# A change to a kernel

A Trainium2 kernel in raw Bass. Each change is traced through the code before it is run; then its result is given, and at the end why.

## The inputs

From the reference program:

~~~python
D_MODEL = 1024
BATCH = 1
SEQ = 256
DEPTH = 2
N_META = 16
N_A = DEPTH // 2
N_B = DEPTH - N_A
N_HEADS = 8
HEAD_DIM = D_MODEL // N_HEADS
D_FF = 2816
CONV_WIDTH = 3
BLOCK = 128
PAD = (-N_META) % BLOCK
LN_EPS = 1e-5
DEEPNORM_ALPHA = (2 * DEPTH) ** 0.25
DEEPNORM_BETA = (8 * DEPTH) ** -0.25
NEG_INF = -1e30
DEPTH_2 = 1
PAD_2 = BLOCK - N_META
EPS = 1e-6
NEG = -1e30
SSD_INNER = 2 * D_MODEL
SSD_HEADDIM = 64
SSD_HEADS = SSD_INNER // SSD_HEADDIM
SSD_GROUPS = 4
SSD_HPG = SSD_HEADS // SSD_GROUPS
SSD_STATE = 128
SSD_CONV = 4
SSD_XBC = SSD_INNER + 2 * SSD_GROUPS * SSD_STATE
ATT_HEADS = 16
ATT_KV_HEADS = 2
ATT_HEADDIM = 64
ATT_GQ = ATT_HEADS // ATT_KV_HEADS
WINDOW = 128
ATT_Q = ATT_HEADS * ATT_HEADDIM
ATT_KV = ATT_KV_HEADS * ATT_HEADDIM
REL_BUCKETS = 32
REL_MAX_DIST = 128
FFN_CONV = 3
N_BRANCH = 2
IN_WIDTHS = (SSD_INNER, SSD_XBC, SSD_HEADS, ATT_Q, ATT_KV, ATT_KV, D_MODEL, D_MODEL)
_drawn_inputs = setup_inputs
def setup_inputs(seed=0):
    out = dict(first_inputs(seed))
    for name, value in second_inputs(seed + 1).items():
        if name != "x":
            out[name + "_2"] = value
    return out
def setup_inputs(seed=0):
    import zlib
    import numpy as np
    out = dict(_drawn_inputs(seed))
    spreads = {}
    factors = {'ssd_conv_b_2': 7.92, 'attn_sinks_2': 8.0, 'gate_b_2': 2.719, 'ffn_conv_b_2': 8.0}
    for name, (base, spread) in spreads.items():
        noise = np.random.default_rng([zlib.crc32(name.encode()), seed]).standard_normal(out[name].shape)
        drawn = base * np.exp(spread * noise) if base else spread * noise
        out[name] = __import__('jax').numpy.asarray(drawn.astype(out[name].dtype))
    for name, factor in factors.items():
        out[name] = (out[name] * factor).astype(out[name].dtype)
    return out
~~~

## The kernel

This version passes the check below. Parts that the changes do not touch are left out, as marked.

~~~python
import math
from contextlib import ExitStack
import numpy as np
import concourse.bass as bass
from concourse import mybir
from concourse.alu_op_type import AluOpType as ALU
F32 = mybir.dt.float32
F32R = mybir.dt.float32r
ACT = mybir.ActivationFunctionType
AX = mybir.AxisListType
T = 272
NMETA = 16
# ... lines 13 to 19 left out
TS = 14
NV = T - TS
# ... lines 22 to 24 left out
NEX = 144 + NV
# ... lines 26 to 38 left out
    both = np.concatenate([dm, db])
# ... lines 40 to 63 left out
        self.after = 0
    def place(self, m):
        return (self.b0, 256 * m) if self.joint else (self.b0 + m, 0)
class Plan:
# ... lines 68 to 73 left out
        self.bank = {}
    def queue(self, n):
        self.pending += n
# ... lines 77 to 112 left out
    def group(self, name, src, nk, c0, nch, free, parts=None, queue=0, bank=None):
# ... lines 114 to 141 left out
        self.pending += queue
        G.after = self.advance(1)
# ... lines 144 to 159 left out
def idle(n):
    for _ in range(n):
        yield
# ... lines 163 to 166 left out
def build(nc, A, out, scratch, ctx):
    def sb(stack, name, shape, dt=F32):
        return stack.enter_context(nc.sbuf_tensor(name, shape, dt))
    def sem(name):
        return ctx.enter_context(nc.semaphore(name))
# ... lines 172 to 182 left out
    mean1, mean5 = sb(ctx, "mean1", [128, 128]), sb(ctx, "mean5", [128, 128])
    cm, tri = sb(ctx, "cm", [128, T]), sb(ctx, "tri", [128, 432])
    RS, LNV, cc = sb(ctx, "RS", [128, T]), sb(ctx, "LNV", [128, T]), sb(ctx, "cc", [128, 4])
    PS = [ctx.enter_context(nc.psum_tensor(f"ps{i}", [128, 512], F32)) for i in range(8)]
# ... lines 187 to 199 left out
    KXH, KXL = sb(b1, "KXH", [128, KD, T], F32R), sb(b1, "KXL", [128, KD, T], F32R)
# ... lines 201 to 214 left out
    with ExitStack() as st:
        WFS = sb(st, "WFS", [128, 8 * 40 + 88], F32R)
# ... lines 217 to 222 left out
    CB = [xf[:, 0:528], xf[:, 528:1056]]
    Z8, L8 = xf[0:8, 1056:1328], xf[0:8, 1328:1600]
    WS = STRIP + MSTRIP
    XM, SMK = rf[0:16, 0:1024], rf[0:16, 1024:1024 + WS]
    HOT = SQ[0:32, :, :].rearrange("p a c -> p (a c)")[:, 0:WS]
    GC = CB[1][:, 256:256 + T]
    ffn_memory(2)
    class Softmax:
        def __init__(self, st, name):
            self.SS = [sb(st, f"{name}SS{i}", [128, 432]) for i in range(2)]
            self.P = [sb(st, f"{name}P{i}", [128, 432]) for i in range(3)]
            self.PT0, self.PT1, self.PT2 = (sb(st, f"{name}PT{i}", [128, n]) for i, n in enumerate((T, 256, 128)))
            self.MX, self.NM, self.SM, self.RC = ([sb(st, f"{name}{x}{i}", [128, 3]) for i in range(2)]
                                                  for x in ("MX", "NM", "SM", "RC"))
    with ExitStack() as st:
        OH, OL = sb(st, "OH", [128, KD, T], F32R), sb(st, "OL", [128, KD, T], F32R)
        QF, KF_, VF = ([sb(st, f"{x}F{i}", [128, 2, T]) for i in range(2)] for x in "QKV")
        VM = [sb(st, f"VM{i}", [128, 3, 128]) for i in range(4)]
        fa = Softmax(st, "fa")
        ZR = sb(st, "ZR", [8, 128], F32R)
    fg.close()
    ffn_memory(3)
    b1.close()
    b2 = ExitStack()
    ma = ExitStack()
    GA = sb(ma, "GA", [128, KD, NV])
    with ExitStack() as st:
        ZS = sb(st, "ZS", [128, 16, NV])
    YH = sb(ma, "YH", [128, 16, NV], F32R)
    CSS, TWO = sb(ma, "CSS", [128, NV], F32R), sb(ma, "TWO", [128, 32], F32R)
    DTT, NCT, PCT = sb(ma, "DTT", [128, 3, 32]), sb(ma, "NCT", [16, 32]), sb(ma, "PCT", [128, 2, 32])
    DTB, AN, DC, DC2 = sb(ma, "DTB", [32, 1]), sb(ma, "AN", [128, 32]), sb(ma, "DC", [128, 16]), sb(ma, "DC2", [128, 32])
    EX2 = sb(ma, "E16", [16, 512])
# ... lines 256 to 261 stand in the diff
        SNK, B2 = sb(st, "SNK", [128, 16]), sb(st, "B2", [128, 16, 272])
        B1, B0 = sb(st, "B1", [128, 16, 16]), sb(st, "B0", [16, 16, 16])
        QR = [sb(st, f"QR{i}", [128, T]) for i in range(8)]
        KK = [sb(st, f"KK{g}", [128, T]) for g in range(2)]
        VV, VN = sb(st, "VV", [128, T]), sb(st, "VN", [128, 3, 128])
        SP = [sb(st, f"SP{i}", [128, 2, 432]) for i in range(2)]
        PT0, PT1, PT2 = (sb(st, f"swPT{i}", [128, 2, n]) for i, n in enumerate((T, 256, 128)))
        MX, NM, SM, RC, ES = (sb(st, f"sw{x}", [128, 2, 3]) for x in ("MX", "NM", "SM", "RC", "ES"))
        NSK = sb(st, "NSK", [128, 16])
    with ExitStack() as st:
        YB = sb(st, "YB", [128, 16, NV])
    YL = sb(ma, "YL", [128, 16, NV], F32R)
    with ExitStack() as st:
        BC = sb(st, "BC", [128, 8, T])
    with ExitStack() as st:
        GS = sb(st, "GS", [128, 8, T])[:, :, 0:NV]
        CBM = sb(st, "CBM", [128, 4, NEX + 16])
        CY = [sb(st, f"CY{i}", [128, 2, T]) for i in range(4)]
        XDT = [sb(st, f"XDT{i}", [128, 3, 128]) for i in range(2)]
        EX = [sb(st, f"EX{i}", [128, 2, NEX]) for i in range(2)]
        TH = [sb(st, f"TH{i}", [128, 2, T]) for i in range(2)]
        SY, VS = sb(st, "SY", [128, 4, NV]), sb(st, "VS", [128, 4, NV])
        SQ3 = SY
    ma.close()
    NO = T - NMETA
    with ExitStack() as st:
        UT2 = sb(st, "UT2", [128, KD, T])
        FH, FL = sb(st, "FH", [128, KF, NO], F32R), sb(st, "FL", [128, KF, NO], F32R)
        with ExitStack() as st2:
            OT, WB, SQJ, FS = (sb(st2, n, w) for n, w in (("OT", [128, 2, D]), ("WB", [128, D]), ("SQJ", [128, 512]),
                                                         ("FS", [128, 8])))
        XFH, XFL = sb(st, "XFH", [128, KD, NV], F32R), sb(st, "XFL", [128, KD, NV], F32R)
        UP = [sb(st, f"UP{i}", [128, 2, NO]) for i in range(2)]
        GT = [sb(st, f"GT{i}", [128, 2, NO]) for i in range(2)]
# ... lines 296 to 327 left out
    s_cb1, s_cbm, s_xt2, s_xd = sem("cb1"), sem("cbm"), sem("xt2"), sem("xd")
    s_eb, s_er, s_ee, s_em, s_y, s_yb, s_yz = (sem(n) for n in ("eb", "er", "ee", "em", "y", "yb", "yz"))
    s_bd, s_b2, s_d2, s_r2, s_x2, s_m2x = (sem(n) for n in ("bd", "b2", "d2", "r2", "x2", "m2x"))
    s_gsq, s_gadd, s_gsum, s_gn, s_yh, s_yl = (sem(n) for n in ("gsq", "gadd", "gsum", "gn", "yh", "yl"))
    s_vs, s_gl, s_gr = sem("vs"), sem("gl"), sem("gr")
# ... lines 333 to 365 left out
    P = Plan()
# ... lines 367 to 369 left out
        P.ring = (0, 2, 4)
# ... lines 371 to 378 left out
        P.ring = (0, 2)
    def plan_norm(i, more=0):
        assert not P.pending
        P.queue(19 + more)
        P.run(("ln", i), 1)
        P.rate, P.credit = 4, 0.01
    def plan_root(i):
        assert P.pending in (10, 47, 19), P.pending
        P.run(("rs", i), 1)
        P.rate, P.credit = 3, 0.0
    P.credit = -6.0
    P.queue(12)
    plan_ffn(0, A["ffn1_wg"][0], A["ffn1_wu"][0], A["ffn1_wd"][0])
    plan_norm(0)
    P.ring = (0, 2, 4)
# ... lines 394 to 405 left out
    P.queue(50)
# ... lines 407 to 412 left out
    P.rate = 24
    plan_kv(0)
    P.drain("kv0")
    P.rate = 6
    for j in range(4):
# ... lines 418 to 422 left out
        P.queue(pipeline_steps(2 * j, 8) + pipeline_steps(2 * j + 1, 8))
    P.queue(sum(pipeline_steps(h, 8) for h in (8, 9, 10)))
    P.run("o", 2)
    P.rate, P.credit = 4.3, 0.0
# ... lines 427 to 429 left out
    P.rate, P.credit = 4, 0.0
# ... lines 431 to 433 left out
    P.bank[4], P.bank[5] = (s_s2, 8), (s_s1, 8)
    plan_ffn(3, A["ffn2_wg"][1], A["ffn2_wu"][1], A["ffn2_wd"][1])
    P.queue(1)
    P.run("ln5", 1)
    P.ring = (0, 2, 4)
    P.group("kv2", W_IN, KD, K0, 2, two(s_cr, 24))
    P.group("dt", W_IN, KD, DT0, 1, [(s_cr, 27)])
    P.queue(1)
    P.drain("rs6")
    P.queue(19)
    P.rate, P.credit = 4.2, 0.0
    for j in range(4):
        P.group(("q2", j), W_IN, KD, Q0 + 256 * j, 2, two(s_cr, 27 + 2 * j))
    P.ring = (0, 2)
    swa_free = P.bank[4], P.bank[5]
    P.queue(6 * 9 + 1)
    P.rate = 5.8
    for j in range(8):
        P.group(("z", j), W_IN, KD, Z0 + 256 * j, 2, two(s_z2, 2 * j))
    for j in range(2):
        P.group(("ga", j), W_IN, KD, GA0 + 256 * j, 2, two(s_gk, 2 * j))
    P.drain("swa")
    P.queue(16)
    P.rate, P.pool = 6, (1, 3)
    for j in range(4):
        P.group(("ya", j), A["w_attn_branch_2"][0], KD, 256 * j, 2, two(s_ga, 2 * j))
    P.drain("ya")
    P.rate = 2
    for j in range(4):
        P.group(("bc", j), W_IN, KD, X_0 + 2048 + 256 * j, 2, two(s_ctap, 6 * j + 4), queue=1)
    P.queue(5)
    def ssd_steps(c):
        return 2 + 2 * (c % 2 == 0 and c < 14) + (c > 6) + (c > 13)
    P.credit, P.rate, P.pool = -1.0, 8, (2,)
    for j in range(8):
        P.group(("xs", j), W_IN, KD, X_0 + 256 * j, 2, two(s_ctap, 6 * (4 + j) + 4))
        if j == 0:
            P.drain("cb")
            P.credit, P.rate = -3.0, 9
            P.queue(2)
        else:
# ... lines 475 to 481 stand in the diff
        if j:
            P.rate = 3.7
    for j in (2, 3):
        P.group(("ga", j), W_IN, KD, GA0 + 256 * j, 2, two(s_gk, 2 * j))
    P.drain("gn")
    P.rate, P.pool = 2, (2,)
    for j in range(4):
        P.group(("ys", j), A["w_ssd_branch_2"][0], 16, 256 * j, 2, two(s_m1, 2 * j))
    for j in range(4):
        P.group(("out2", j), A["w_out_2"][0], KD, 256 * j, 2, two(s_h2, 2 * j), queue=1)
    P.drain("out2")
    P.queue(1)
    P.rate, P.credit = 1.7, 0.0
    P.ring, P.pool = (0, 2, 4), ()
    for j in range(11):
        P.group(("fg", j), A["w_ffn_in_2"][0], KD, FF + 256 * j, 2, two(s_ft, 8 * j + 2))
        P.group(("fu", j), A["w_ffn_in_2"][0], KD, 256 * j, 2, two(s_ft, 8 * j + 6))
    assert not P.pending
    fd_pair = P.ring[(P.pair + 1) % 3]
    fd_bank, fd_free = (6, 7, fd_pair, fd_pair + 1), (P.bank[fd_pair], P.bank[fd_pair + 1])
    for j in range(KF // 2):
        P.rows(("fd", j), A["w_ffn_out_2"][0], 2 * j, KF)
    fd_acc = P.n_acc
    units, groups, at = P.units, P.groups, P.at
    x_0 = Xs(XH, XL, s_xh, s_xl, 0, 0, T)
    x_conv, x_f1 = Xs(XHW, XLW, s_xh, s_xl, 8, 0, T + 2), Xs(XHW, XLW, s_xh, s_xl, 16, 0, T + 2)
    x_kv, x_f2 = Xs(KXH, KXL, s_xh, s_xl, 32, 0, T), Xs(XHW, XLW, s_xh, s_xl, 24, NMETA, T + 2)
    x_q, x_f3 = Xs(XH, XL, s_xh, s_xl, 40, NMETA, T), Xs(XHW, XLW, s_xh, s_xl, 48, NMETA, T + 2)
    x_mixu = Xs(UH, UL, s_xh, s_xl, 56, 0, T)
    x_mix, x_mixs = Xs(XH, XL, s_xh, s_xl, 64, 0, T), Xs(XH, XL, s_xh, s_xl, 64, TS, T)
    x_out, x_ff = Xs(XH, XL, s_xh, s_xl, 72, TS, T), Xs(XH, XL, s_xh, s_xl, 88, TS, T)
    x_ffu = Xs(XFH, XFL, s_xh, s_xl, 80, 0, NV)
    var_done = (1, 2, 3, 4, 5, 13)
    x_hid = [Xs(HH[f], HL[f], s_hh, s_hl, 22 * f, n0, T) for f, n0 in enumerate((0, 0, NMETA, NMETA))]
    x_ch, x_o = Xs(CH, CL, s_ch, s_cl, 0, 0, T), Xs(OH, OL, s_oh, s_ol, 0, NMETA, T)
    x_a, x_y = Xs(AH, AL, s_ah, s_al, 0, 0, NV), Xs(YH, YL, s_yh, s_yl, 0, 0, NV)
# ... lines 518 to 625 left out
    def pe_swa(e, r):
# ... lines 627 to 660 left out
        if r:
# ... lines 662 to 664 left out
            for n, (n0, rows_, Pt) in enumerate(((0, 16, PT0), (16, 128, PT1), (144, 128, PT2))):
                for par in range(2):
                    mm = e.matmul(PS[7][64 * par:64 * par + 64, n0:T], VN[0:rows_, n, gs], Pt[0:rows_, par, :],
                                  start=n == 0, stop=n == 2)
            mm.then_inc(s_av, 1)
        yield
    def pe_swa_turn(e, r, par):
        P2 = SP[r % 2]
        e.transpose(PS[6][0:16, 0:16], P2[0:16, par, 416:432], ident[0:16, 0:16])
        e.transpose(PS[6][0:16, 16:144], P2[:, par, 272:288], ident[:])
        e.transpose(PS[6][0:16, 144:272], P2[:, par, 0:16], ident[:])
        e.transpose(PS[6][:, 272:400], P2[:, par, 144:272], ident[:]).then_inc(s_t6, 1)
    def pe_swa_scores(e, r):
        e.wait_ge(s_cr, 27 + r + 1)
        for c0, q0, q1, k1 in ((0, 144, 272, T), (272, 16, 144, 144), (416, 0, 16, 16)):
            for par in range(2):
                hh = slice(64 * par, 64 * par + 64)
                mm = e.matmul(PS[4 + par][0:q1 - q0, c0:c0 + k1], QR[r][hh, q0:q1], KK[r // 4][hh, 0:k1],
                              start=True, stop=True)
                if c0 == 416:
                    mm.then_inc(s_sc2, 1)
    def pe_ssd_y(e, c):
        if c:
            e.wait_ge(s_yb, c)
        else:
            e.wait_ge(s_m2x, 1)
        e.wait_ge(s_xd, c + 1)
        e.wait_ge(s_em, c + 1)
        for n, (rows_, x0, x1) in enumerate(((128, 144, NEX), (128, 0, 144), (16, 0, 16))):
            for par in range(2):
                h = 2 * c + par
                M = EX[c % 2][:, par, x0:x1] if n < 2 else EX2[:, 16 * h:16 * h + 16]
                mm = e.matmul(PS[7][64 * par:64 * par + 64, T - (x1 - x0):T],
                              XDT[c % 2][0:rows_, n, 64 * par:64 * par + 64], M, start=n == 0, stop=n == 2)
                if n == 2:
# ... lines 700 to 709 stand in the diff
                e.wait_ge(s_p, n_p)
                e.wait_ge(s_xl, 7)
            else:
                e.wait_ge(s_par, t)
            n = nrow[t]
            e.transpose(PS[6][:, 0:n], prow[0:n, t, :], ident[0:n, 0:n]).then_inc(s_pt, 1)
            yield
        yield from idle(8)
        yield from pe_norm(e, 0, 0)
        yield from pe_norm(e, 1, 0)
        yield from pe_norm(e, 2, 0, 9)
        for k in range(KD):
            if k == 0:
                e.wait_ge(s_wfl, 1)
            e.wait_ge(s_xh, 32 + k + 1)
            e.matmul(PS[6][:, 0:T], WFS[:, 40 * k:40 * k + 128], KXH[:, k, :], start=k == 0, stop=False)
            e.wait_ge(s_xl, 32 + k + 1)
            mm = e.matmul(PS[6][:, 0:T], WFS[:, 40 * k:40 * k + 128], KXL[:, k, :], start=False, stop=k == KD - 1)
            if k == KD - 1:
                mm.then_inc(s_lg, 1)
            yield
        yield from idle(1 + 1 + 3 + 1 + 9 + 1 + 1)
        e.wait_ge(s_cum, 10)
        for i in (1, 2):
            q0, q1 = QT[i]
            tr = e.transpose(PS[6][0:q1 - q0, 8 * i:8 * i + 8], GC[0:8, q0:q1], ident[0:8, 0:8])
        tr.then_inc(s_gt, 1)
        yield
        e.wait_ge(s_b, 48)
        e.wait_ge(s_ctt, 1)
        for k in range(KD):
            tr = e.transpose(PS[6][:, 16 * k:16 * k + 16], XM[:, k * 128:(k + 1) * 128], ident[0:16, 0:16])
        tr.then_inc(s_mt, 1)
        yield
# ... lines 744 to 771 left out
        e.matmul(CST[:, 32:64], tri[:, 128:256], DTA[:, 0, 0:32], start=True, stop=False)
        e.matmul(CST[:, 32:64], tri[:, 272:400], DTA[:, 1, 0:32], start=False, stop=True)
        e.matmul(CST[0:16, 64:96], tri[:, 256:272], DTA[:, 0, 0:32], start=True, stop=False)
        e.matmul(CST[0:16, 64:96], tri[:, 400:416], DTA[:, 1, 0:32], start=False, stop=False)
        e.matmul(CST[0:16, 64:96], tri[0:16, 416:432], DTA[0:16, 2, 0:32], start=False, stop=True)
        e.matmul(DCP[:, 0:T], DTA[:, 0, :], tri[:, 0:T], start=True, stop=False)
        e.matmul(DCP[:, 128:T], DTA[:, 1, :], tri[:, 272:416], start=False, stop=False)
        e.matmul(DCP[:, 256:T], DTA[0:16, 2, :], tri[0:16, 416:432], start=False, stop=True).then_inc(s_dT, 1)
        yield
        yield
        yield
        e.wait_ge(s_bd, 1)
        e.matmul(PS[7][0:16, :], tri[0:32, 128:144], BD[:], start=True, stop=True).then_inc(s_b2, 1)
        yield
        yield from idle(2)
        for r in range(9):
            yield from pe_swa(e, r)
        yield from idle(1 + 16 + 4)
        for g in range(4):
            b, Bm, Cm = 4 + g % 2, BC[:, g, :], BC[:, 4 + g, :]
            e.wait_ge(s_cz, 4 + g + 1)
            if g > 1:
                e.wait_ge(s_cbm, 2 * (g - 1))
            e.matmul(PS[b][:, 144:NEX], Bm[:, 0:128], Cm[:, TS:T], start=True, stop=True)
            e.matmul(PS[b][:, 0:144], Bm[:, 128:256], Cm[:, 128:272], start=True, stop=True)
            e.matmul(PS[b][0:16, NEX:NEX + 16], Bm[:, 256:272], Cm[:, 256:272], start=True, stop=True).then_inc(s_cb1, 1)
            yield
        yield
        yield from idle(2)
        for c in range(16):
            if c > 1:
                pe_ssd_y(e, c - 2)
            e.wait_ge(s_cz, 8 + c + 1)
            if c == 0:
# ... lines 806 to 813 stand in the diff
            tr.then_inc(s_xt2, 1)
            if c == 0:
                e.wait_ge(s_cbm, 8)
                e.wait_ge(s_csl, 2)
            else:
                e.wait_ge(s_er, c)
            for par in range(2):
                h = 2 * c + par
                e.matmul(PS[4 + par][:, 0:NV], TWO[:, h:h + 1].to_broadcast([128, 128]), CSS[:],
                         start=True, stop=True).then_inc(s_eb, 1)
            yield
            yield from idle(c % 2 == 0 and c < 14)
# ... lines 826 to 834 stand in the diff
        yield
        pe_ssd_y(e, 15)
# ... lines 837 to 843 stand in the diff
        yield from idle(4)
        for k in range(4):
            if k == 0:
                e.wait_ge(s_qa, 26)
            if k == 2:
                e.wait_ge(s_sq2, 8)
            mm = e.matmul(PS[6][:, 0:NV], mean1[:], SQ3[:, k, :], start=k == 0, stop=k == 3)
        mm.then_inc(s_sum, 1)
        yield
    def pe_last(e):
        e.wait_ge(s_rs, 8)
        e.wait_ge(s_yb, 16)
        e.wait_ge(s_h2, 8)
        for t in range(2):
            for half in range(2):
                if t:
                    e.wait_ge(*fd_free[half])
                for k in range(4):
                    n0 = NMETA + 128 * t
                    e.matmul(PS[fd_bank[2 * t + half]][:, 128 * k:128 * k + 128], H[:, 4 * half + k, n0:n0 + 128],
                             ident[:], is_transpose=True, start=k == 0, stop=False)
        for j in range(KF // 2):
            u = groups["fd", j].units[0]
            hi, lo = wh[u.n % NH], wl[u.n % NR]
            for t in range(2):
                for half in range(2):
                    o = PS[fd_bank[2 * t + half]][:]
                    for k in range(2):
                        kk, q = u.kg + k, 2 * half + k
                        if t == 0:
                            e.wait_ge(s_lo, u.lo[q][1])
                        if t == 0 and half == 0:
                            e.wait_ge(s_hl, 88 + kk + 1)
                        xh, xl = (x[:, kk, 128 * t:128 * t + 128] for x in (FH, FL))
                        e.matmul(o, xh, hi[:, u.cut[q]], start=False, stop=False)
                        e.matmul(o, xh, lo[:, u.cut[q]], start=False, stop=False)
                        mm = e.matmul(o, xl, hi[:, u.cut[q]], start=False, stop=u.last and k == 1)
                    if u.last:
                        mm.then_inc(s_acc, 1)
            if not u.last:
                mm.then_inc(s_unit, 1)
    def gemm(e, side, name, x, fresh=False):
        G = groups[name]
        N = x.n1 - x.n0
        for u in G.units:
# ... lines 889 to 899 left out
            for part in range(2):
                for k in range(u.g):
# ... lines 902 to 910 left out
                    for m in range(G.nch):
# ... lines 912 to 916 left out
                        mm = e.matmul(o, hi[:, k, c], xk, start=begin, stop=stop)
                        if part == 0:
                            e.matmul(o, lo[:, k, c], xk, start=False, stop=False)
                        elif end and u.last:
                            mm.then_inc(s_acc, 1)
                        elif end and m == G.nch - 1:
                            mm.then_inc(s_unit, 1)
# ... lines 924 to 997 left out
    def act_norm(e, i, n0, hi=None):
        t, r0 = col["ln_bias"]
        e.wait_ge(s_ls, 5 * i + 1)
        e.activation(XHW[:, :, T:T + 2], PV[:, t, r0 + 8 * i:r0 + 8 * i + 8].unsqueeze(2).to_broadcast([128, KD, 2]), ACT.Copy)
        for k in range(KD):
            e.wait_ge(s_cen, 5 * i + (1, 2, 3, 3, 4, 4, 5, 5)[k])
            e.activation(XH[:, k, n0:T], XC[:, k, n0:T], ACT.Copy, scale=pc("ln_gain", 8 * i + k)).then_inc(s_xh, 1)
# ... lines 1005 to 1015 left out
        if hi is not None:
            e.wait_ge(s_f, 48)
            e.wait_ge(s_wfz, 1)
            e.activation(WFA[:, :, 0:8], WF[:], ACT.Copy).then_inc(s_wfh, 1)
# ... lines 1020 to 1055 left out
    def act_mix_high(e, i):
        if 0 < i <= KD:
            e.wait_ge(s_ut, i)
            e.activation(XH[:, i - 1, :], SQ[:, (i - 1) % 4, :], ACT.Copy).then_inc(s_xh, 1)
# ... lines 1060 to 1107 left out
    def act_fa(e, h):
        if h < 8:
# ... lines 1110 to 1114 left out
            e.activation(VM[h % 4][0:16, 0, :], PS[6][0:16, 0:128], ACT.Copy).then_inc(s_vm, 1)
            e.activation(VM[h % 4][:, 1:3, :], src3(PS[6][:, 128:384], 2), ACT.Copy).then_inc(s_vm, 1)
            yield
        if 0 <= h - 3 < 8:
            g = h - 3
            e.wait_ge(s_av, g + 1)
            e.activation(OH[:, g, 16:T], PS[7][:, 16:T], ACT.Copy).then_inc(s_oh, 1)
# ... lines 1122 to 1124 left out
        if 0 <= h - 2 < 8:
# ... lines 1126 to 1129 left out
            e.activation(fa.PT0[0:16, 16:272], PS[6][0:16, 16:272], ACT.Copy).then_inc(s_p6, 1)
            e.activation(fa.PT2[:], PS[6][:, 272:400], ACT.Copy).then_inc(s_p6, 1)
# ... lines 1132 to 1138 left out
        if 0 <= h - 2 < 8:
            g = h - 2
            e.wait_ge(s_t7, g + 1)
            e.activation(fa.PT1[:], PS[7][:, 0:256], ACT.Copy).then_inc(s_p7, 1)
            yield
    def act_swa_out(e, r):
# ... lines 1145 to 1147 left out
        e.activation(AH[:, r - 1, :], PS[7][:, TS:T], ACT.Copy).then_inc(s_ah, 1)
    def act_swa_turned(e, r, par):
# ... lines 1150 to 1152 left out
        e.activation(PT0[0:16, par, :], PS[6][0:16, 0:272], ACT.Copy).then_inc(s_p6, 1)
        e.activation(PT2[:, par, :], PS[6][:, 272:400], ACT.Copy).then_inc(s_p6, 1)
    def act_swa(e, r):
        P2 = SP[r % 2]
        yield
        if r > 1:
            act_swa_out(e, r - 1)
        if r:
            act_swa_turned(e, r, 0)
        yield
        if r < 8:
            e.wait_ge(s_nm, 8 + r + 1)
            for par in range(2):
                for q in (2, 1, 0):
                    (c0, c1), n = COLS[q], 16 if q == 0 else 128
                    e.activation(P2[0:n, par, c0:c1], P2[0:n, par, c0:c1], ACT.Exp, bias=NM[0:n, par, q:q + 1],
                                 accum_out=SM[0:n, par, q:q + 1])
            e.wait_ge(s_es, r + 1)
            e.activation(ES[:], ES[:], ACT.Exp).then_inc(s_ex, 1)
        yield
        if r:
            act_swa_turned(e, r, 1)
            e.wait_ge(s_t7, 8 + r)
            e.activation(PT1[:], src3(PS[7][:, :], 2), ACT.Copy).then_inc(s_p7, 1)
        yield
        yield
        yield
    def act_conv_end(e, q):
        dst = [BC[:, 2 * q + m, :] for m in range(2)] if q < 4 else [CY[(q - 4) % 4][:, m, :] for m in range(2)]
        if q > 1:
            e.wait_ge(s_cz, 2 * (q - 2) + 2)
        for m in range(2):
            e.wait_ge(s_ctap, 6 * q + 4 + m + 1)
            e.activation(TH[q % 2][:, m, :], dst[m], ACT.Tanh, scale=0.5).then_inc(s_th, 1)
    def act_gn(e, g, step):
        if step == 0:
            e.wait_ge(s_yz, 4 * g + 4)
            if g:
                e.wait_ge(s_gsum, g)
# ... lines 1192 to 1198 stand in the diff
        e.wait_ge(s_gl, g1 - 1)
        e.activation(VS[:, g0:g1, :], VS[:, g0:g1, :], ACT.Exp, scale=-0.5).then_inc(s_gr, 1)
    def act_gn_high(e, g):
        e.wait_ge(s_gn, g + 1)
        for k in range(4 * g, 4 * g + 4):
            e.activation(YH[:, k, :], YB[:, k, :], ACT.Copy, scale=pc("ssd_norm_w_2", k)).then_inc(s_yh, 1)
    def act_steps(e):
        for t in range(4):
            n = nrow[t]
            e.wait_ge(s_pt, t + 1)
            e.activation(PV[:, t, 0:n], PS[6][:, 0:n], ACT.Copy).then_inc(s_par, 1)
            yield
        yield from idle(8)
        e.wait_ge(s_par, 4)
        yield from act_norm(e, 0, 0)
        yield from act_norm(e, 1, 0)
        yield from act_norm(e, 2, 0, KXH)
        yield from idle(8)
        e.wait_ge(s_lg, 1)
        e.activation(Z8, PS[6][32:40, 0:T], ACT.Copy).then_inc(s_zl, 1)
        yield
        e.preload_act_table_set("natural_log_exp_and_others")
        yield
        yield from act_softplus(e, Z8, 8, L8, s_sp)
        yield from idle(10)
        e.wait_ge(s_cum, 10)
        e.activation(NCF[:], GC, ACT.Copy, scale=-1.0).then_inc(s_nc, 1)
        yield
        e.wait_ge(s_nc, 1)
        e.activation(NCH[:], NCF[:], ACT.Copy).then_inc(s_nch, 1)
        yield
        e.wait_ge(s_gt, 1)
        e.activation(CTT[:, 1:3, :], src3(PS[6][:, 8:24], 2), ACT.Copy).then_inc(s_ctt, 1)
        yield
# ... lines 1233 to 1255 left out
    def act_dt(e):
# ... lines 1257 to 1260 left out
        e.activation(VN[0:16, 0, :], PS[6][0:16, 0:128], ACT.Copy).then_inc(s_vm, 1)
        e.activation(VN[:, 1:3, :], src3(PS[6][:, 128:384], 2), ACT.Copy).then_inc(s_vm, 1)
# ... lines 1263 to 1266 left out
        e.wait_ge(s_dT, 1)
        e.activation(DTT[:, 0:2, :], src3(PS[6][:, 0:64], 2), ACT.Copy, scale=0.5).then_inc(s_dtt, 1)
        e.activation(DTT[0:16, 2, :], PS[6][0:16, 64:96], ACT.Copy, scale=0.5).then_inc(s_dtt, 1)
        yield from idle(5)
        e.wait_ge(s_dT, 2)
        e.activation(CSS[:], DCP[:, TS:T], ACT.Copy).then_inc(s_csh, 1)
        e.activation(PCT[:], src3(CST[:, 0:64], 2), ACT.Copy).then_inc(s_dtt, 1)
        e.activation(NCT[:], CST[0:16, 64:96], ACT.Copy, scale=-1.0).then_inc(s_dtt, 1)
        yield
        yield
        yield
        yield
        e.wait_ge(s_d2, 1)
        e.activation(EX2[:], EX2[:], ACT.Relu, scale=-1.0).then_inc(s_r2, 1)
        e.wait_ge(s_r2, 1)
        e.activation(EX2[:], EX2[:], ACT.Exp, scale=-1.0).then_inc(s_x2, 1)
        yield
    def act_heads(e):
        for c in range(16):
            yield
            E = EX[c % 2]
            if c > 1:
                e.wait_ge(s_y, 2 * c - 2)
            for par in range(2):
                h = 2 * c + par
                e.wait_ge(s_eb, h + 1)
                e.activation(E[:, par, 0:144], PS[4 + par][:, 114:NV], ACT.Relu, scale=-1.0, bias=PCT[:, 1, h:h + 1])
                er = e.activation(E[:, par, 144:], PS[4 + par][:, 0:NV], ACT.Relu, scale=-1.0, bias=PCT[:, 0, h:h + 1])
            er.then_inc(s_er, 1)
            e.wait_ge(s_er, c + 1)
            e.activation(E[:], E[:], ACT.Exp, scale=-1.0).then_inc(s_ee, 1)
            yield
            if c % 2 == 0 and c < 14:
                act_conv_end(e, 5 + c // 2)
# ... lines 1301 to 1310 stand in the diff
        yield
        act_gn_high(e, 0)
        yield
        yield
        act_gn(e, 2, 3)
        act_gn_root(e, 2, 3)
        yield
        act_gn_high(e, 1)
        yield
        act_gn(e, 3, 0)
# ... lines 1321 to 1329 stand in the diff
        yield
        yield
        for j in range(4):
            e.wait_ge(s_h2, 2 * j + 2)
            if j > 1:
                e.wait_ge(s_qa, 24 + j - 1)
            q = slice(2 * min(j, 1), 2 * min(j, 1) + 2)
            e.activation(SQ3[:, q, :], H[:, 2 * j:2 * j + 2, TS:T], ACT.Square).then_inc(s_sq2, 1)
            yield
        yield
    def high(e, u, q):
        c = u.cut[q]
        if q == 0:
            e.wait_ge(s_raw[u.n % NR], 16 * (u.n // NR + 1))
            if u.n >= NH:
                which, count = units[u.n - NH].done
                e.wait_ge(s_acc if which == "acc" else s_unit, count)
        e.activation(wh[u.n % NH][:, c], raw[u.n % NR][:, c], ACT.Copy).then_inc(s_hi, 1)
    def splits(e, side, G, piece, upto=4):
        for u in G.units:
            ahead = units[u.n + LA] if u.n + LA < len(units) else None
            for point in range(2 * u.g):
                if point in u.split_at and ahead and u.split_at[point] < min(upto, ahead.npiece):
                    piece(e, ahead, u.split_at[point])
                if point:
                    side.run(u.steps[point - 1])
    def scalar(e):
        side = Side(act_steps(e))
        def group(name):
            splits(e, side, groups[name], high)
            return PS[groups[name].b0], groups[name]
        def take(name, dst, s, m, scale=1.0):
            G = groups[name]
            e.wait_ge(s_acc, G.acc + m + 1)
            e.activation(dst, PS[G.b0 + m][:, 0:dst.shape[-1]], ACT.Copy, scale=scale).then_inc(s, 1)
        def ffn(f, n0):
# ... lines 1366 to 1377 left out
            for j in range(11):
# ... lines 1379 to 1388 left out
                for m in range(2):
                    e.wait_ge(s_hp, 22 * f + 2 * j + m + 1)
                    e.activation(HH[f][:, 2 * j + m, n0:T], sg[:, m, n0:T], ACT.Copy).then_inc(s_hh, 1)
# ... lines 1392 to 1419 left out
        for c in range(KD):
            e.wait_ge(s_xt, c + 1)
            e.activation(XH[:, c, :], PS[4 + c % 4][:, 0:T], ACT.Copy).then_inc(s_xh, 1)
# ... lines 1423 to 1430 left out
        for j in range(4):
# ... lines 1432 to 1445 left out
            for m in range(2):
                e.wait_ge(s_cb, 2 * j + m + 1)
                e.activation(CH[:, 2 * j + m, :], Y[j % 2][:, m, :], ACT.Copy).then_inc(s_ch, 1)
# ... lines 1449 to 1493 left out
        for j in range(4):
            group(("q2", j))
            if j == 0:
                for g in range(2):
                    for par in range(2):
                        e.activation(KK[g][64 * par:64 * par + 64, :], QR[7][64 * g:64 * g + 64, :],
                                     ACT.Copy).then_inc(s_kz, 1)
            if j == 1:
                for a in range(2):
                    pp = slice(64 * a, 64 * a + 64)
                    e.activation(DC[pp, :], DC2[pp, :].rearrange("p (c a) -> p c a", a=2)[:, :, a], ACT.Copy,
# ... lines 1505 to 1539 left out
        for j in (2, 3):
            group(("ga", j))
            for m in range(2):
                take(("ga", j), TH[j - 2][:, m, 0:NV], s_gk, m)
# ... lines 1544 to 1549 left out
        for k in range(4, KD):
            t = TH[k // 2 - 2][:, k % 2, 0:NV]
            e.activation(t, t, ACT.Sigmoid, bias=pc("gate_b_2", 8 + k)).then_inc(s_gg, 1)
        for j in range(4):
            group(("ys", j))
            for m in range(2):
                e.wait_ge(s_m2, 2 * j + m + 1)
                e.activation(XH[:, 2 * j + m, TS:T], GS[:, 2 * j + m, :], ACT.Copy).then_inc(s_xh, 1)
            side.run(groups["ys", j].after)
        e.preload_act_table_set("natural_log_exp_and_others")
        for j in range(4):
            group(("out2", j))
            for m in range(2):
                e.wait_ge(s_h2, 2 * j + m + 1)
                e.activation(XFH[:, 2 * j + m, :], H[:, 2 * j + m, TS:T], ACT.Copy,
# ... lines 1565 to 1567 left out
        for j in range(11):
            group(("fg", j))
            if j == 0:
                e.wait_ge(s_sum, 2)
                act_rstd(e, PS[6][:, 0:NV], 1, NV, 7)
# ... lines 1573 to 1576 left out
            if j == 0:
                for k in range(KD):
                    e.wait_ge(s_ut, 8 + k + 1)
                    e.activation(XH[:, k, TS:T], UT2[:, k, 0:NV], ACT.Copy,
# ... lines 1581 to 1584 left out
            for m in range(2):
                e.wait_ge(s_fm, 2 * j + m + 1)
                e.activation(FH[:, 2 * j + m, :], UP[j % 2][:, m, :], ACT.Copy).then_inc(s_hh, 1)
# ... lines 1588 to 1591 left out
        for t in range(2):
# ... lines 1593 to 1608 left out
            e.activation(OT[:, t, 0:512], OT[:, t, 0:512], ACT.Copy, scale=RS[:, t:t + 1]).then_inc(s_oa, 1)
# ... lines 1610 to 1905 left out
    def dve_heads(e):
# ... lines 1907 to 1912 left out
            e.wait_ge(s_cb1, g + 1)
            e.scalar_tensor_tensor(out=CBM[:, g, 0:144], in0=PS[b][:, 0:144], scalar=0.25, in1=tri[:, 272:416],
                                   op0=ALU.mult, op1=ALU.mult)
            e.scalar_tensor_tensor(out=CBM[:, g, 144:NEX], in0=PS[b][:, 144:NEX], scalar=0.25, in1=tri[:, TS:T],
                                   op0=ALU.mult, op1=ALU.mult).then_inc(s_cbm, 1)
            e.scalar_tensor_tensor(out=CBM[0:16, g, NEX:], in0=PS[b][0:16, NEX:NEX + 16], scalar=0.25,
                                   in1=tri[0:16, 416:432], op0=ALU.mult, op1=ALU.mult).then_inc(s_cbm, 1)
            yield
        yield
        yield
        dve_conv_end(e, 4)
        yield
        for c in range(16):
            if c > 1:
                dve_ssd_y(e, c - 2)
            e.wait_ge(s_xt2, c + 1)
            if c == 0:
                e.wait_ge(s_dtt, 4)
            if c > 1:
                e.wait_ge(s_y, 2 * (c - 2) + 2)
            o = XDT[c % 2][:, 0:2, :].rearrange("p t (h d) -> p t h d", h=2)
            e.tensor_tensor(o, PS[6][:, 0:256].rearrange("p (t h d) -> p t h d", t=2, h=2),
                            DTT[:, 0:2, 2 * c:2 * c + 2].unsqueeze(3).to_broadcast([128, 2, 2, 64]), ALU.mult)
            e.tensor_tensor(XDT[c % 2][0:16, 2, :].rearrange("p (h d) -> p h d", h=2),
                            PS[6][0:16, 256:384].rearrange("p (h d) -> p h d", h=2),
                            DTT[0:16, 2, 2 * c:2 * c + 2].unsqueeze(2).to_broadcast([16, 2, 64]),
                            ALU.mult).then_inc(s_xd, 1)
            yield
            yield from idle(c % 2 == 0 and c < 14)
            yield
            if c % 2 == 0 and c < 14:
                dve_conv_end(e, 5 + c // 2)
                yield
            if c > 6:
# ... lines 1947 to 1957 stand in the diff
        dve_ssd_y(e, 15)
        yield
        dve_gn_scale(e, 1)
        yield
        dve_gn_low(e, 0)
        yield
        dve_gn_low(e, 1)
        yield
        dve_gn_add(e, 3)
        yield
# ... lines 1968 to 1976 stand in the diff
        yield
        for j in (1, 2):
            e.wait_ge(s_sq2, 4 + j + 1)
            if j == 2:
                e.wait_ge(s_qa, 25)
            e.tensor_tensor(SQ3[:, 0:2, :], SQ3[:, 0:2, :], SQ3[:, 2:4, :], ALU.add).then_inc(s_qa, 1)
            yield
        yield from idle(1 + 1)
    def dve_conv_end(e, q):
        dst = [BC[:, 2 * q + m, :] for m in range(2)] if q < 4 else [CY[(q - 4) % 4][:, m, :] for m in range(2)]
        for m in range(2):
            e.wait_ge(s_th, 2 * q + m + 1)
            e.scalar_tensor_tensor(out=dst[m], in0=TH[q % 2][:, m, :], scalar=1.0, in1=dst[m], op0=ALU.add,
                                   op1=ALU.mult).then_inc(s_cz, 1)
    def dve_gn_add(e, g):
        e.wait_ge(s_gsq, g + 1)
        e.tensor_tensor(SY[:, 0:2, :], SY[:, 0:2, :], SY[:, 2:4, :], ALU.add).then_inc(s_gadd, 1)
        e.wait_ge(s_gadd, 2 * g + 1)
        e.tensor_tensor(SY[:, 0, :], SY[:, 0, :], SY[:, 1, :], ALU.add).then_inc(s_gadd, 1)
    def dve_gn_scale(e, g):
        e.wait_ge(s_gr, max(1, g))
        s = slice(4 * g, 4 * g + 4)
        e.tensor_tensor(YB[:, s, :], YB[:, s, :], VS[:, g, :].unsqueeze(1).to_broadcast([128, 4, NV]),
                        ALU.mult).then_inc(s_gn, 1)
    def dve_gn_low(e, g):
        for k in range(4 * g, 4 * g + 4):
            e.wait_ge(s_yh, k + 1)
            e.scalar_tensor_tensor(out=YL[:, k, :], in0=YB[:, k, :], scalar=pc("ssd_norm_w_2", k),
                                   in1=YH[:, k, :].bitcast(F32), op0=ALU.mult, op1=ALU.subtract).then_inc(s_yl, 1)
    def dve_ssd_y(e, c):
        e.wait_ge(s_y, 2 * c + 2)
        if c == 0:
            e.wait_ge(s_dc, 2)
        e.scalar_tensor_tensor(out=YB[:, c, :], in0=CY[(c // 2) % 4][:, c % 2, TS:T], scalar=DC[:, c:c + 1],
# ... lines 2011 to 2018 left out
    def vector(e):
# ... lines 2020 to 2120 left out
        def ff_norm(chunks):
            for k in chunks:
                e.wait_ge(s_xh, 88 + k + 1)
                e.scalar_tensor_tensor(out=XL[:, k, TS:T], in0=UT2[:, k, 0:NV], scalar=pc("norm_ffn_w_2", k),
                                       in1=XH[:, k, TS:T].bitcast(F32), op0=ALU.mult,
                                       op1=ALU.subtract).then_inc(s_xl, 1)
        def ff_root(name):
            G = groups[name]
            for m in range(2):
                e.wait_ge(s_acc, G.acc + m + 1)
                o = PS[G.b0 + m][:, 0:NV]
                e.tensor_tensor(o, o, RS[:, 0:NV], ALU.mult).then_inc(s_fr, 1)
        e.memset(XHW[:, 7, :].bitcast(F32), 1.0).then_inc(s_const, 1)
        e.memset(mean1[:], 1.0 / 1024)
        e.memset(mean5[:], 1.0 / 512)
# ... lines 2136 to 2256 left out
        for j in range(4):
            G = group(("ya", j))
            for m in range(2):
                k = 2 * j + m
                e.wait_ge(s_acc, G.acc + m + 1)
                if k < 4:
                    e.wait_ge(s_gg, k + 1)
                    e.tensor_tensor(GA[:, k, :], GA[:, k, :], PS[G.b0 + m][:, 0:NV], ALU.mult).then_inc(s_ga, 1)
                else:
                    e.tensor_copy(GA[:, k, :], PS[G.b0 + m][:, 0:NV]).then_inc(s_ga, 1)
# ... lines 2267 to 2277 left out
        for j in range(4):
# ... lines 2279 to 2282 left out
            e.tensor_tensor(GA[:, 4 + j, :], GA[:, 4 + j, :], TH[j // 2][:, j % 2, 0:NV], ALU.mult).then_inc(s_ga, 1)
            for m in range(2):
# ... lines 2285 to 2287 left out
                e.tensor_tensor(GS[:, k, :], GS[:, k, :], PS[G.b0 + m][:, 0:NV], ALU.mult).then_inc(s_m1, 1)
# ... lines 2289 to 2311 left out
        for j in range(11):
            s = j % 2
            side.run(conv3(("fg", j), 2 * j, GT[s], 22 + 2 * j).after)
            if j == 0:
                for k in range(KD):
                    e.tensor_tensor(UT2[:, k, 0:NV], H[:, k, TS:T], RS[:, 0:NV], ALU.mult).then_inc(s_ut, 1)
# ... lines 2318 to 2340 left out
    def pool_steps(e):
# ... lines 2342 to 2356 left out
                yield
            yield from idle(2 * (0 <= h - 2 < 8) + (h < 8))
        yield from idle(19 + 1 + 1 + 19)
        for r in range(9):
            yield from idle(3)
            if r < 8:
                P2 = SP[r % 2]
                e.wait_ge(s_rc, 8 + r + 1)
                for q in (2, 1, 0):
                    (c0, c1), n = COLS[q], 16 if q == 0 else 128
                    e.tensor_tensor(P2[0:n, :, c0:c1], P2[0:n, :, c0:c1],
                                    RC[0:n, :, q:q + 1].to_broadcast([n, 2, c1 - c0]), ALU.mult).then_inc(s_pn, 1)
            yield
            yield
            yield
        yield
        yield from idle(16 + 4 + 4)
        e.wait_ge(s_cbm, 8)
        e.wait_ge(s_x2, 1)
        e.tensor_tensor(EX2[:].rearrange("p (g h t) -> p g h t", g=4, h=8), EX2[:].rearrange("p (g h t) -> p g h t", g=4, h=8),
                        CBM[0:16, :, NEX:].unsqueeze(2).to_broadcast([16, 4, 8, 16]), ALU.mult).then_inc(s_m2x, 1)
        yield
        yield from idle(2)
        for c in range(16):
            if c > 1:
                pool_ssd_y(e, c - 2)
            yield
            e.wait_ge(s_ee, c + 1)
            e.tensor_tensor(EX[c % 2][:], EX[c % 2][:], CBM[:, c // 4, 0:NEX].unsqueeze(1).to_broadcast([128, 2, NEX]),
                            ALU.mult).then_inc(s_em, 1)
            yield
            yield from idle(2 * (c % 2 == 0 and c < 14) + (c > 6) + (c > 13))
        pool_ssd_y(e, 14)
        yield
# ... lines 2391 to 2397 stand in the diff
        for q in (2, 1):
            c0, c1 = COLS[q]
            e.tensor_scalar(Pt[:, c0:c1], Pt[:, c0:c1], sm.RC[i][:, q:q + 1], None, ALU.mult).then_inc(s_pn, 1)
    def pool_ssd_y(e, c):
        e.wait_ge(s_yb, c + 1)
        if c == 0:
            e.wait_ge(s_zs, 16)
        e.tensor_tensor(YB[:, c, :], YB[:, c, :], ZS[:, c, :], ALU.mult).then_inc(s_yz, 1)
    def low_pool(e, u, q):
        where, count = u.lo[q]
        if where == "pool":
            c = u.cut[q]
            e.wait_ge(s_hi, u.hi[q])
            e.tensor_tensor(wl[u.n % NR][:, c], raw[u.n % NR][:, c], wh[u.n % NH][:, c].bitcast(F32),
                            ALU.subtract).then_inc(s_lop, 1)
    def pool(e):
        side = Side(pool_steps(e))
        def group(name):
            splits(e, side, groups[name], low_pool)
            side.run(groups[name].after)
        def ffn(f):
            for j in range(11):
                group(("gate", f, j))
                group(("up", f, j))
                if f and j == 0:
                    side.run(at["rs", (0, 1, 2, 4)[f]])
            side.run(at["ffn", f])
            for j in range(4):
                group(("down", f, j))
        e.wait_ge(s_raw[0], 16)
        e.dma_start(cm[:], A["c_cm"]).then_inc(s_c, 16)
        e.dma_start(tri[:], A["c_tri"]).then_inc(s_c, 16)
        for t, r0, n, v in prows:
            e.dma_start(prow[r0:r0 + n, t, :], v).then_inc(s_p, 16)
# ... lines 2432 to 2561 left out
~~~

## The check

Each version is built for the chip and then run in the instruction-level simulator with its race detector on. The run must end, and the outputs must be finite and agree with the reference within bounds. A version can fail by a data race, a semaphore race, a deadlock, NaN or inf, wrong values, a read of memory that it has not written, or a refusal by the build. The simulator fills memory that was never written with NaN and refuses most reads of bytes that still belong to an earlier tile. The race detector takes semaphore waits and drains, with what follows from them, as order. Queue order serves between TensorE's matmuls and transposes, except in the row-tile case below; on another engine it does not order a compute instruction's write after an earlier compute instruction's read, whatever the distance. It also counts as data races, when nothing orders them, two engines on one PSUM bank and 32-partition quadrant, reads included; two matmuls from different row tiles of one tiling mode into one bank and quadrant; and two Pool instructions in which different Q7 cores both read or both write the same 16 partitions, the cores being counted from each operand's start partition. A wait on an engine's compute instruction covers its earlier compute instructions. Most reads of SBUF or PSUM bytes last written under another tensor's name are refused, padding included.

## Change 1, to the kernel above

~~~diff
--- before.py
+++ after.py
@@ -256,6 +256,7 @@
     with ExitStack() as st:
         ZD, LD, BD = sb(st, "ZD", [32, T]), sb(st, "LD", [32, T]), sb(st, "BD", [32, 512])
         DTA = sb(st, "DTA", [128, 3, 128])
+    GN = [PS[4 + i][:, NV:NV + NV // 2] for i in range(2)]
     CST, DCP = PS[6][:, 96:192], PS[6][:, 192:192 + T]
     with ExitStack() as st:
         AH, AL = sb(st, "AH", [128, KD, NV], F32R), sb(st, "AL", [128, KD, NV], F32R)
@@ -475,7 +476,7 @@
             steps = ssd_steps(2 * j - 2) + ssd_steps(2 * j - 1)
             P.queue(steps)
             P.rate = steps + 0.3
-    P.queue(ssd_steps(14) + ssd_steps(15) + 12)
+    P.queue(ssd_steps(14) + ssd_steps(15) + 14)
     P.rate, P.pool = 9, ()
     for j in range(4):
         P.group(("gs", j), W_IN, KD, GS0 + 256 * j, 2, two(s_gs2, 2 * j))
@@ -700,10 +701,11 @@
                     mm.then_inc(s_y, 1)
     def pe_gn(e, g):
         e.wait_ge(s_gadd, 2 * g + 2)
-        e.wait_ge(s_xd, (11, 15, 16, 16)[g])
         if g:
             e.wait_ge(s_vs, g)
-        e.matmul(PS[6][:, 0:NV], mean5[:], SY[:, 0, :], start=True, stop=True).then_inc(s_gsum, 1)
+        for i in range(2):
+            mm = e.matmul(GN[i], mean5[:], SY[:, 0, NV // 2 * i:NV // 2 * (i + 1)], start=True, stop=True)
+        mm.then_inc(s_gsum, 1)
     def pe_steps(e):
         for t in range(4):
             if t == 0:
@@ -806,8 +808,6 @@
                 e.wait_ge(s_p6, 48)
             else:
                 e.wait_ge(s_xd, c)
-            if c in (11, 15):
-                e.wait_ge(s_vs, (c - 7) // 4)
             x = CY[(c // 2) % 4][:, c % 2, :]
             for i, (t0, t1) in enumerate(ST):
                 tr = e.transpose(PS[6][0:t1 - t0, 128 * i:128 * i + 128], x[:, t0:t1], ident[:])
@@ -826,9 +826,11 @@
             yield
             yield from idle(c % 2 == 0 and c < 14)
             if c > 6:
-                if (c - 7) % 4 == 3:
-                    pe_gn(e, (c - 7) // 4)
+                if c == 10:
+                    pe_gn(e, 0)
                 yield
+            if c == 14:
+                pe_gn(e, 1)
             yield from idle(c > 13)
         pe_ssd_y(e, 14)
         yield
@@ -837,7 +839,7 @@
         yield
         pe_gn(e, 2)
         yield
-        yield from idle(4)
+        yield from idle(6)
         pe_gn(e, 3)
         yield
         yield from idle(3)
@@ -1192,7 +1194,8 @@
             e.activation(SY[:], YB[:, 4 * g:4 * g + 4, :], ACT.Square).then_inc(s_gsq, 1)
         if step == 3:
             e.wait_ge(s_gsum, g + 1)
-            e.activation(VS[:, g, :], PS[6][:, 0:NV], ACT.Copy).then_inc(s_vs, 1)
+            e.activation(VS[:, g, 0:NV // 2], GN[0], ACT.Copy)
+            e.activation(VS[:, g, NV // 2:NV], GN[1], ACT.Copy).then_inc(s_vs, 1)
     def act_gn_root(e, g0, g1):
         e.wait_ge(s_vs, g1)
         e.activation(VS[:, g0:g1, :], VS[:, g0:g1, :], ACT.Ln, bias=cc[:, 1:2]).then_inc(s_gl, 1)
@@ -1301,10 +1304,12 @@
                 yield
                 yield
             if c > 6:
-                act_gn(e, (c - 7) // 4, (c - 7) % 4)
+                if c != 14:
+                    act_gn(e, (c - 7) // 4, (c - 7) % 4)
                 yield
             if c == 14:
                 e.preload_act_table_set("natural_log_exp_and_others")
+                act_gn(e, 1, 3)
                 act_gn_root(e, 0, 2)
             if c > 13:
                 yield
@@ -1321,9 +1326,11 @@
         yield
         yield
         yield
+        act_gn_high(e, 2)
+        yield
+        yield
         act_gn(e, 3, 3)
         act_gn_root(e, 3, 4)
-        act_gn_high(e, 2)
         yield
         yield
         act_gn_high(e, 3)
@@ -1947,11 +1954,10 @@
                 if (c - 7) % 4 == 2:
                     dve_gn_add(e, (c - 7) // 4)
                 yield
-            if c == 15:
-                dve_gn_scale(e, 0)
             if c > 13:
                 yield
         dve_ssd_y(e, 14)
+        dve_gn_scale(e, 0)
         yield
         dve_gn_add(e, 2)
         yield
@@ -1968,9 +1974,11 @@
         dve_gn_scale(e, 2)
         yield
         yield
+        dve_gn_low(e, 2)
+        yield
+        yield
         dve_gn_scale(e, 3)
         yield
-        dve_gn_low(e, 2)
         yield
         dve_gn_low(e, 3)
         yield
@@ -2391,7 +2399,7 @@
         yield
         pool_ssd_y(e, 15)
         yield
-        yield from idle(9 + 4 + 1)
+        yield from idle(11 + 4 + 1)
     def pool_normalise(e, sm, h):
         i, Pt = h % 2, sm.P[h % 3]
         e.wait_ge(s_rc, h + 1)
~~~

### Trace

1. The hunks in order.
 - New `GN`: two views, columns 258:387 of `PS[4]` and `PS[5]` (NV = 272 − 14 = 258, NV // 2 = 129).
 - Plan: the queue after the head loop goes from + 12 to + 14 steps.
 - `pe_gn`: drops the `s_xd` wait. It writes `GN[0]` and `GN[1]` instead of `PS[6][:, 0:NV]`, and `s_gsum` rises on the second matmul.
 - `pe_steps` at c = 11 and 15: drops `e.wait_ge(s_vs, (c - 7) // 4)`.
 - `pe_gn(0)` stays at c = 10, while `pe_gn(1)` moves one step later within c = 14. The idle before `pe_gn(3)` goes from 4 to 6.
 - `act_gn` step 3: two copies from `GN` into the halves of `VS[:, g]`.
 - `act_heads`: step 3 of group 1 moves beside the root, and `act_gn_high(2)` moves ahead of `act_gn(e, 3, 3)` and its root.
 - `dve_heads`: `dve_gn_scale(0)` moves after `dve_ssd_y(14)`, and `dve_gn_low(2)` moves ahead of `dve_gn_scale(3)`.
 - `pool_steps`: idle 9 becomes 11.

2. Operands. Each `GN` view is [128, 129] fp32 ending at column 387 of 512, so it stays in one bank. `SY[:, 0, 0:129]` and `SY[:, 0, 129:258]` cover all 258 columns, and so do the two `VS` halves. TensorE writes PSUM and ScalarE reads it, both allowed. `start=True` clears has_written bits over the whole bank, but the `s_eb` matmuls there are single start/stop groups, so no partial sum is lost. Shapes and values close.

3. Step counts. PE gains 2 idles. ACT gains two yields around `act_gn_high(e, 2)`. DVE gains two yields after `dve_gn_low(e, 2)`. Pool goes 9 to 11 and the plan 12 to 14. All five agree at +2. `ssd_steps(10)` = 2 + 2 + 1 = 5, which PE meets with its two `yield` and `idle` pairs plus the c > 6 yield.

4. Can the moved group-1 work deadlock? PE at c = 14 needs `s_gadd` 4, from DVE at c = 13, and `s_vs` 1, from ACT at c = 10. ACT at c = 14 then waits `s_gsum` 2, copies, raises `s_vs` to 2, and enters `act_gn_root(e, 0, 2)`, whose wait for 2 is met. `s_gr` becomes 1, and `dve_gn_scale(0)` waits for max(1, 0) = 1. `act_gn(e, 2, 0)` at c = 15 waits `s_gsum` 2, which is already met. No cycle appears.

5. The tail. `act_gn_high(e, 2)` waits `s_gn` 3. DVE supplies it with `dve_gn_scale(e, 2)`, whose own wait is `s_gr` 2 from `act_gn_root(e, 2, 3)`. `dve_gn_low(e, 2)` then waits `s_yh` 9 to 12. The `s_gr` series 1, 2, 3 matches roots (0,2), (2,3) and (3,4). Nothing in this ordering waits on a later instruction of its own engine.

6. Who else uses banks 4 and 5? In the head loop PE writes `PS[4 + par][:, 0:NV]` for each c (`s_eb`), and ACT reads both banks with the two Relu instructions per par, raising `s_er` on the last. The columns differ from `GN`, but the Trainium skill's PSUM page states that a collision is judged by bank and 32-partition quadrant, disjoint columns included. All these accesses span 128 partitions, so every pair of PE and ACT accesses to one of these banks needs an order.

7. Question: is the `pe_gn(0)` write ordered after ACT's Relu of c = 10? At c = 10 PE waits `s_er` 10 (c = 9 finished) and issues the two matmuls that raise `s_eb` to 21 and 22. ACT then reads banks 4 and 5. Four side steps later PE runs `pe_gn(e, 0)`, whose one wait is `e.wait_ge(s_gadd, 2)`. That count comes from DVE's `dve_gn_add(0)` at c = 9, after `s_gsq` 1, which ACT raised at c = 7. Neither follows ACT's c = 10 Relu, which raises `s_er` to 11. No printed wait for `s_er` 11 precedes this write. The gemm between has waits on left-out lines (the lookahead `LA` is unseen), so a cover by chance cannot be excluded from print for this pair.

8. Question: are ACT's reads of `GN` at c = 10 ordered before PE's next write to these banks? ACT at c = 10 runs Relu (`s_er` to 11), Exp, `act_conv_end`, then `act_gn(e, 0, 3)`: wait `s_gsum` 1, copy `GN[0]` from bank 4, copy `GN[1]` from bank 5 raising `s_vs` to 1. PE at c = 11 waits:
 - `pe_ssd_y(9)`: `s_yb` 9, `s_xd` 10, `s_em` 10. The last follows ACT's Exp for c = 9.
 - `s_cz` 20, which rests on conv end q = 9, an ACT instruction of c = 8.
 - `s_xd` 11, from DVE's c = 10 product, which follows `s_xt2` 11 and `s_y` 18.
 - `e.wait_ge(s_er, c)` with c = 11. That increment stands before the `GN` copies in ACT's program, so it does not cover them.
 Then PE writes `PS[4][:, 0:258]` and `PS[5][:, 0:258]`.

9. Before the change the same step held `e.wait_ge(s_vs, 1)` at c = 11, standing before the transposes and hence before these matmuls. That wait would have covered the `GN` copies, and the diff removes it. Could something indirect replace it? The printed readers of `s_vs` are `pe_gn` for groups 1 to 3, the first at c = 14, and `act_gn_root`; all come later. A gemm wait that rests on `s_hi` could cover only if its split was issued on ACT after the copies. `splits` works on `units[u.n + LA]`, ahead of the unit being consumed, and the copies sit in the last step before c = 11, so PE would have to wait at once on a split made after them. `LA` is left out, but a split made ahead makes that unlikely.

10. The timing is close too: `s_gsum` from PE releases the ACT copies, while PE one side step later has every printed wait for c = 11 possibly met and writes bank 4.

11. The other trips. At c = 14 `pe_gn(e, 1)` waits `s_gadd` 4 and `s_vs` 1 and writes `GN` after the `s_eb` matmuls of c = 14, with no printed wait for `s_er` 15. At c = 15 PE writes banks 4 and 5 after `s_er` 15, while ACT's group-1 copies come after that increment; the removed `s_vs` 2 would have ordered them. Both pairs repeat. Groups 2 and 3 come after the loop, with `s_vs` 2 and 3 waited and no further head matmul, so they are milder.

12. Weighing. Shapes, step counts, values and progress all close. What fails is order on banks 4 and 5: first the `pe_gn(0)` write against ACT's Relu reads at c = 10, then the c = 11 `s_eb` matmuls against ACT's `GN` copies. The second pair is the surer one, because its wait was deleted. The unseen gemm waits are the only remaining cover and are unlikely to serve all four places. The forecast is a PSUM bank conflict between TensorE and ScalarE.

Verdict before the run: it fails with a data race (chance of passing: 8 in 100).

### Result

The version failed with a data race.

~~~text
PsumBankConflict: PSUM bank conflict (core 0): PE WRITE(ps4) and the earlier Activation READ(ps4) both use PSUM bank 4, partitions 0-31, and nothing orders them: the earlier instruction is Activation instruction #1525 and engine PE is only synchronized with Activation instructions through #1518.
Prior Instruction I-3389 : ACT Activation out=[dt.float32@EX0_set+144:[[804, 128], [1, 258]]] in=[dt.float32@ps4_set:[[512, 128], [1, 258]], dt.float32@PCT_set+20:[[64, 128], [1, 1]], -1, 0] func=ActivationFunctionType.Relu 
Current Instruction I-20640 :  PE Matmult wait:S[gadd]>=2 out=[dt.float32@ps4_set+258:[[512, 128], [1, 129]]] in=[dt.float32@SY_set:[[1032, 128], [1, 129]], dt.float32@mean5_set:[[128, 128], [1, 128]]] start_tensor_calc=True stop_tensor_calc=True tile_size=(128, 128) tile_position=(0, 0) 
~~~

## Trying a fix

Step 7 found this write: PE's Matmult on `ps4` columns 258 to 386 with `s_gadd` 2 is `pe_gn(0)`, and the unordered Activation read #1525 is a 258-column Relu, past the covered #1518. Step 7's missing `s_er` wait must return; steps 8 and 11 show its siblings.

~~~diff
--- before.py
+++ after.py
@@ -702,4 +702,5 @@
     def pe_gn(e, g):
         e.wait_ge(s_gadd, 2 * g + 2)
+        e.wait_ge(s_er, (11, 15, 16, 16)[g])
         if g:
             e.wait_ge(s_vs, g)
@@ -818,4 +819,6 @@
             else:
                 e.wait_ge(s_er, c)
+            if c in (11, 15):
+                e.wait_ge(s_vs, (c - 7) // 4)
             for par in range(2):
                 h = 2 * c + par
~~~

The `s_er` waits put each `GN` write after the head's Relu reads; the `s_vs` waits put the head matmuls of c = 11 and 15 after the `GN` copies, while the transposes stay free of them. The new risk is a deadlock, but each awaited ACT instruction stands in an earlier side step and needs only earlier PE matmuls. Later users of banks 4 and 5 follow `s_yh` 16. A hidden fault in the moved tail remains possible. Chance of passing: 88 in 100.

The patched version passed the check.

The run confirms the patched version under this check; it was not run on a chip. The patch cures the fault. The `s_er` wait in `pe_gn` is new and does not return: no such wait stood there before the change, when the group sums went to bank 6. Only the `s_vs` wait at c = 11 and 15 comes back, now after the transposes. Its two entries of 16 only repeat order, since `s_gadd` 6 already follows ACT's c = 15 Relus. It gives up some overlap: at c = 11 and 15 the head matmuls again wait for the group copies, though the transposes stay free. Neither wait was tested alone. That later users of banks 4 and 5 follow `s_yh` 16 rests on left-out gemm waits.

## Why change 1 failed

The deciding rule, in the message and on the Trainium skill's PSUM page, is that two engines conflict by bank and 32-partition quadrant, disjoint columns included. Before the change, bank 6 was guarded by the `s_xd` and `s_vs` waits that the diff drops, and no group sum entered banks 4 and 5.

A chip would be harmed if the two accesses overlap: the page gives `PSUM_COLLISION` and wrong data for reads.

The trace in hindsight. Step 7 decided it: it names the reported pair. Step 12 ranked the c = 11 pair as surer, but the run stopped earlier, at step 7's pair. The result settles step 7's doubt: the left-out gemm waits do not cover that pair. The pairs of steps 8, 9 and 11 were not reported, so they are only likely; step 9 rested partly on the unseen `LA`. The patched version orders all of them: `s_er` 11 and 15 stand before the group writes, and `s_vs` 1 and 2 before the next head matmuls.

To carry over. When a PSUM result moves into spare columns of a bank that another loop uses, list every access of that bank's quadrants by any other engine, and check that something orders them both before the new write and before the bank's next reuse. Waits that guarded the old bank may be dropped only where the accesses to the new bank are ordered, by a wait or a drain or by what follows from one.
